# A change to a kernel

A Trainium2 kernel in Tile for eight cores. Each change is traced through the code before it is run; then its result is given, and at the end why.

## The inputs

From the reference program:

~~~python
D_MODEL = 1024
BATCH = 1
SEQ = 1024
DEPTH = 1
D_HEAD = 64
A_WIDTH = D_MODEL // 4
B_HEADS = (D_MODEL // 2) // D_HEAD
B_WIDTH = B_HEADS * D_HEAD
C_WIDTH = D_MODEL // 4
D_MIX = A_WIDTH + B_WIDTH + C_WIDTH
SPLIT_SIZES = (A_WIDTH, A_WIDTH, A_WIDTH,
               B_WIDTH, B_WIDTH, B_WIDTH,
               C_WIDTH, C_WIDTH)
IN_COLS = sum(SPLIT_SIZES)
DILATED_BRANCHES = ((128, 1), (512, 4), (2048, 16))
BLK = 128
NUM_BUCKETS = 32
MAX_DISTANCE = 2048
SHORT_CONV = 3
CONFORMER_CONV = 31
FFN_CONV = 3
D_FF = ((8 * D_MODEL // 3 + 127) // 128) * 128
EPS = 1e-6
NEG = -1e30
kernel_name = 'hybrid_shortconv_dilatedattn_conformer_trunk'
_drawn_inputs = setup_float32
def setup_float32(seed: int = 0) -> dict:
    key = jax.random.key(0)
    ks = jax.random.split(key, 20)
    f32 = jnp.float32
    def nrm(k, shape, scale):
        return jax.random.normal(k, shape, f32) * scale
    return {
        'x': nrm(ks[0], (BATCH, SEQ, D_MODEL), 1.0),
        'norm_mix_g': 1.0 + nrm(ks[1], (DEPTH, D_MODEL), 0.02),
        'w_in': nrm(ks[2], (DEPTH, D_MODEL, IN_COLS), D_MODEL ** -0.5),
        'conv_a_w': nrm(ks[3], (DEPTH, SHORT_CONV, A_WIDTH), SHORT_CONV ** -0.5),
        'conv_c_w': nrm(ks[4], (DEPTH, CONFORMER_CONV, C_WIDTH), CONFORMER_CONV ** -0.5),
        'conv_c_b': nrm(ks[5], (DEPTH, C_WIDTH), 0.02),
        'ln_c_g': 1.0 + nrm(ks[6], (DEPTH, C_WIDTH), 0.02),
        'ln_c_b': nrm(ks[7], (DEPTH, C_WIDTH), 0.02),
        'out_norm_g': 1.0 + nrm(ks[8], (DEPTH, D_MIX), 0.02),
        'w_out': nrm(ks[9], (DEPTH, D_MIX, D_MODEL), D_MIX ** -0.5),
        'norm_ffn_g': 1.0 + nrm(ks[10], (DEPTH, D_MODEL), 0.02),
        'w_up': nrm(ks[11], (DEPTH, D_MODEL, 2 * D_FF), D_MODEL ** -0.5),
        'conv_f_w': nrm(ks[12], (DEPTH, FFN_CONV, 2 * D_FF), FFN_CONV ** -0.5),
        'w_down': nrm(ks[13], (DEPTH, D_FF, D_MODEL), D_FF ** -0.5),
        'rel_bias': nrm(ks[14], (NUM_BUCKETS, B_HEADS), 0.5),
        'final_g': 1.0 + nrm(ks[15], (D_MODEL,), 0.02),
    }
def setup_float32(seed=0):
    import zlib
    import numpy as np
    out = dict(_drawn_inputs(seed))
    spreads = {}
    factors = {'conv_c_b': 3.675,
     'ln_c_g': 5.919,
     'ln_c_b': 7.292,
     'out_norm_g': 3.947,
     'norm_ffn_g': 5.157,
     'final_g': 2.867}
    for name, (base, spread) in spreads.items():
        noise = np.random.default_rng([zlib.crc32(name.encode()), seed]).standard_normal(out[name].shape)
        drawn = base * np.exp(spread * noise) if base else spread * noise
        out[name] = __import__('jax').numpy.asarray(drawn.astype(out[name].dtype))
    for name, factor in factors.items():
        out[name] = (out[name] * factor).astype(out[name].dtype)
    return out
def setup_inputs():
    return {k: jnp.asarray(v).astype(jnp.bfloat16) for k, v in setup_float32(0).items()}
~~~

## The kernel

This version passes the check below. Parts that the changes do not touch are left out, as marked.

~~~python
import math
import ml_dtypes
import numpy as np
import concourse.bass as bass
import concourse.tile as tile
from concourse import mybir
BF = mybir.dt.bfloat16
F32 = mybir.dt.float32
AF = mybir.ActivationFunctionType
ALU = mybir.AluOpType
AX = mybir.AxisListType
NEG = -1e30
EPS = 1e-6
S = 1024
D = 1024
DFF = 2816
L1, L3 = 383, 255
def input_shard_spec():
    return {}
def _bucket(dist):
    d = np.maximum(dist, 1).astype(np.float32)
    large = 16 + (np.log(d / np.float32(16)) / np.float32(math.log(128.0)) * np.float32(16)).astype(np.int32)
    large = np.minimum(large, 31)
    return np.where(dist < 16, dist, large)
# ... lines 25 to 46 left out
    ident = np.eye(128, dtype=np.float32)
# ... lines 48 to 59 left out
def kernel(tc, ins, outs):
# ... lines 61 to 63 left out
    w_in = ins["w_in"][0].rearrange("(k p) n -> p k n", p=128)
# ... lines 65 to 75 left out
    scr = nc.dram_tensor("c_scr", [1, ohw], BF)
# ... lines 77 to 79 left out
    with ExitStack() as st:
# ... lines 81 to 84 left out
        early = early_cm.enter_context(tc.sbuf_pool(name="early", bufs=1))
        def PS(shape, dt=F32, name="ps"):
            return psum.tile(shape, dt, name=name, tag="ps")
        MS = mybir.EngineType
        ms1 = ExitStack()
        ms1.enter_context(tc.manual_schedule(engines={MS.PE, MS.Activation, MS.DVE, MS.Pool, MS.SP}))
        rb = pool.tile([33, 1], BF, name="rb")
        nc.vector.memset(rb[32:33, :], 1.0)
        xts = []
        xT = early.tile([128, 8, 32 + S], BF, name="xT")
        vec = early.tile([70, 128], BF, name="vec")
        vecb = early.tile([24, 128], BF, name="vecb")
        cfl = pool.tile([44, 3, 128], BF, name="cf")
        gb8 = early.tile([8, 64], BF, name="gb8")
        VO = {}
        rows = [0, 0]
        def vrow(eng, which, nm, src, n):
            t = (vec, vecb)[which]
            r = rows[which]
            eng.dma_start(out=t[r : r + n, :], in_=src)
            VO[nm] = (which, r)
            rows[which] += n
        wqkv = early.tile([128, 8, 192], BF, name="wqkv")
        oht = early.tile([33, ohw], BF, name="oht")
        idn = pool.tile([128, 384], BF, name="idn")
        cst = early.tile([128, 1548], BF, name="cst")
        nc.scalar.dma_start(out=oht[:], in_=oh_t[:, :])
        nc.scalar.dma_start(out=idn[:], in_=cst_t[:, 0:384])
        ident = idn[:, 0:128]
# ... lines 114 to 121 left out
        def load_x(i):
            xt = early.tile([128, D], BF, name="xt", tag="xt", bufs=8)
            nc.sync.dma_start(out=xt[:], in_=x[128 * i : 128 * i + 128, :])
            xts.append(xt)
        load_x(0)
        nc.sync.dma_start(out=rb[0:32, :], in_=ins["rel_bias"][:, bass.ds(pid, 1)])
        for i in range(1, 4):
            load_x(i)
        for j in range(3):
            nc.sync.dma_start(
                out=wqkv[:, :, 64 * j : 64 * j + 64],
                in_=w_in[:, :, bass.ds(pid * 64 + 768 + 512 * j, 64)],
            )
        for i in range(4, 8):
            load_x(i)
        hmask = pool.tile([128, 1], F32, name="hmask")
        nc.sync.dma_start(out=hmask[:], in_=hm_t[bass.ds(pid, 1), :].rearrange("a p -> p a"))
        Rr = early.tile([128, 32 + S], F32, name="Rr")
        ones = pool.tile([128, 4, 128], BF, name="ones")
# ... lines 141 to 144 left out
        one1 = pool.tile([128, 1], F32, name="one1")
        nc.vector.memset(one1[:], 1.0)
        nc.gpsimd.memset(xT[:, :, 0:32], 0.0)
        nc.gpsimd.memset(Rr[:, 0:32], 0.0)
        oT = [psacc.tile([128, 512], F32, name=f"oT{i}") for i in range(2)]
        def warm(n):
            for _ in range(n):
                nc.tensor.matmul(oT[0][:], lhsT=ones[:, 3, :], rhs=ones[:].rearrange("p a b -> p (a b)"), start=True, stop=True, skip_group_check=True)
        cmat = pool.tile([128, 2, 128], BF, name="cmat")
        nc.gpsimd.memset(cmat[:, 1, :], -1.0 / 256)
        mhalf = pool.tile([128, 4], F32, name="mhalf")
        nc.gpsimd.memset(mhalf[:], -0.5)
        warm(4)
        offs = np.cumsum([0] + [a.shape[1] for a in oh])
        nb = ohw // 128
        bp = PS([128, nb], name="bp")
        for b in range(nb):
            nc.tensor.matmul(bp[:, b : b + 1], lhsT=oht[:, 128 * b : 128 * b + 128], rhs=rb[:], start=True, stop=True)
        bvt = early.tile([128, nb], BF, name="bvt")
        nc.vector.tensor_copy(bvt[:], bp[:])
        bq = PS([nb, 128], BF, name="bq")
        nc.tensor.transpose(bq[:], bvt[:], ident)
        bvec = early.tile([nb, 128], BF, name="bvec")
        nc.vector.tensor_copy(bvec[:], bq[:])
        nc.gpsimd.dma_start(out=scr[:, :].rearrange("o (b p) -> (o b) p", p=128), in_=bvec[:])
        T12 = early.tile([128, 4, 256], BF, name="T12")
        T33 = early.tile([128, 2, 128], BF, name="T33")
        T1, TT1, T2, TT2 = (T12[:, i, :] for i in range(4))
        T3, TT3 = (T33[:, i, :] for i in range(2))
        w_c = early.tile([128, 8, 512], BF, name="w_c")
        w_a = early.tile([128, 8, 768], BF, name="w_a")
        for kk in range(2):
            nc.sync.dma_start(out=w_c[:, 4 * kk : 4 * kk + 4, :], in_=w_in[:, 4 * kk : 4 * kk + 4, 2304:2816])
            if kk == 0:
                nc.sync.dma_start(out=T12[:], in_=bass.AP(scr, 0, [[1, 128], [L1, 4], [1, 256]]))
                nc.sync.dma_start(out=T33[:], in_=bass.AP(scr, int(offs[4]), [[1, 128], [L3, 2], [1, 128]]))
        nc.sync.dma_start(out=cst[:], in_=cst_t[:, 384:1932])
        vrow(nc.sync, 1, "ca", ins["conv_a_w"][0].rearrange("j (h p) -> (j h) p", p=128), 6)
        vrow(nc.sync, 1, "cb", ins["conv_c_b"][0].rearrange("(h p) -> h p", p=128), 2)
        for kk in range(2):
            nc.sync.dma_start(out=w_a[:, 4 * kk : 4 * kk + 4, :], in_=w_in[:, 4 * kk : 4 * kk + 4, 0:768])
        vrow(nc.sync, 1, "lg", ins["ln_c_g"][0].rearrange("(h p) -> h p", p=128), 2)
        vrow(nc.sync, 1, "lb", ins["ln_c_b"][0].rearrange("(h p) -> h p", p=128), 2)
        nc.sync.dma_start(out=gb8[:], in_=ins["out_norm_g"][0, 256:768].rearrange("(h p) -> h p", p=64))
        dg = early.tile([128, 62, 128], BF, name="dg")
        P1 = early.tile([128, 8, 256], BF, name="P1")
        P2a = early.tile([128, 4, 256], BF, name="P2a")
        P2b = early.tile([128, 4, 128], BF, name="P2b")
        P3 = early.tile([128, 8, 128], BF, name="P3")
        qa = early.tile([65, S], BF, name="qa")
        ka = early.tile([65, S], BF, name="ka")
        vT = early.tile([64, S], BF, name="vT")
        dr = early.tile([65, 1024], BF, name="dr")
        num = early.tile([64, 1024], BF, name="num")
        Vb = []
        for b in range(3):
            vb = early.tile([128, 8, 128], BF, name=f"V{b}")
            nc.gpsimd.memset(vb[:, :, 64:128], 1.0)
            Vb.append(vb)
        nc.gpsimd.memset(ka[64:65, :], 1.0)
        woa = early.tile([128, 2, D], BF, name="woa")
        wob = early.tile([64, 8, D], BF, name="wob")
        woc = early.tile([128, 2, D], BF, name="woc")
        nc.sync.dma_start(out=wob[:], in_=w_out[256:768, :].rearrange("(k p) n -> p k n", p=64))
        vrow(nc.sync, 1, "goa", ins["out_norm_g"][0, 0:256].rearrange("(h p) -> h p", p=128), 2)
        vrow(nc.sync, 1, "goc", ins["out_norm_g"][0, 768:1024].rearrange("(h p) -> h p", p=128), 2)
        vrow(nc.sync, 1, "gf", ins["norm_ffn_g"][0].rearrange("(h p) -> h p", p=128), 8)
        nc.sync.dma_start(out=woa[:], in_=w_out[0:256, :].rearrange("(k p) n -> p k n", p=128))
        nc.sync.dma_start(out=woc[:], in_=w_out[768:1024, :].rearrange("(k p) n -> p k n", p=128))
        nc.sync.dma_start(out=cfl[:], in_=ins["conv_f_w"][0].rearrange("j (m p) -> m j p", p=128))
        wup01 = pool.tile([128, 2, 8, 2, 256], BF, name="wup01", tag="gather")
        wup = []
        def load_wup(t, c):
            for hf in range(2):
                o = hf * DFF + 256 * c
                nc.sync.dma_start(out=t[:, :, hf, :], in_=w_up[:, :, o : o + 256])
            wup.append(t)
        for c in range(2):
            load_wup(wup01[:, c], c)
        vecT = [pool.tile([128, 70], F32, name="vecT"), pool.tile([128, 24], F32, name="vecTb")]
        def vtrans(which):
            n = rows[which]
            vps = PS([128, n], BF, name="vps")
            nc.tensor.transpose(vps[:], (vec, vecb)[which][0:n, :], ident[0:n, 0:n])
            nc.vector.tensor_copy(vecT[which][:, 0:n], vps[:])
        def V(nm, i=0):
            w, r = VO[nm]
            return vecT[w][:, r + i : r + i + 1]
        ss = pool.tile([128, 8], F32, name="ss")
        rs = pool.tile([128, 8], F32, name="rs")
        rsb = pool.tile([128, 2, 8], BF, name="rsb")
        junk = early.tile([128, D], BF, name="junk")
        def xtile(i):
            tp = PS([128, 8, 128], BF, name="tp")
            for k in range(8):
                nc.tensor.transpose(tp[:, k, :], xts[i][:, 128 * k : 128 * k + 128], ident)
            nc.scalar.activation(junk[:], xts[i][:], AF.Square, accum_out=ss[:, i : i + 1])
            nc.vector.tensor_copy(xT[:, :, 32 + 128 * i : 160 + 128 * i], tp[:])
        def rstd(n):
            g = slice(4 * n, 4 * n + 4)
            nc.gpsimd.tensor_scalar(rs[:, g], ss[:, g], 1.0 / D, EPS, op0=ALU.mult, op1=ALU.add)
            nc.gpsimd.tensor_tensor(rs[:, g], rs[:, g], mhalf[:], op=ALU.pow)
            nc.gpsimd.tensor_copy(rsb[:, 0, g], rs[:, g])
            nc.gpsimd.tensor_tensor(rsb[:, 1, g], rs[:, g], rsb[:, 0, g], op=ALU.subtract)
        def rows_of_rstd(n):
            rp = PS([128, 4, 128], name="rrp")
            for j in range(4):
                for w in range(2):
                    nc.tensor.matmul(
                        rp[:, j, :],
                        lhsT=rsb[:, w, 4 * n + j : 4 * n + j + 1].to_broadcast([128, 128]),
                        rhs=ident,
                        start=(w == 0),
                        stop=(w == 1),
                    )
            return lambda: nc.scalar.copy(Rr[:, 32 + 512 * n : 544 + 512 * n], rp[:].rearrange("p j q -> p (j q)"))
        zps, zvs = {}, {}
        def zqk(n):
            xs = slice(32 + 512 * n, 544 + 512 * n)
            zps[n] = PS([128, 512], name="zqk")
            for k in range(8):
                nc.tensor.matmul(zps[n][:], lhsT=wqkv[:, k, 0:128], rhs=xT[:, k, xs], start=(k == 0), stop=(k == 7))
        def zv(n):
            xs = slice(32 + 512 * n, 544 + 512 * n)
            zvs[n] = PS([64, 512], name="zv")
            for k in range(8):
                nc.tensor.matmul(zvs[n][:], lhsT=wqkv[:, k, 128:192], rhs=xT[:, k, xs], start=(k == 0), stop=(k == 7))
        def evac(n):
            sl = slice(512 * n, 512 * n + 512)
            xs = slice(32 + 512 * n, 544 + 512 * n)
            nc.vector.scalar_tensor_tensor(qa[0:64, sl], zps[n][0:64, :], 0.125, Rr[0:64, xs], op0=ALU.mult, op1=ALU.mult)
            nc.vector.tensor_tensor(ka[0:64, sl], zps[n][64:128, :], Rr[64:128, xs], op=ALU.mult)
        def evacv(n):
            sl = slice(512 * n, 512 * n + 512)
            xs = slice(32 + 512 * n, 544 + 512 * n)
            nc.vector.tensor_tensor(vT[:, sl], zvs[n][:], Rr[0:64, xs], op=ALU.mult)
        xtile(0)
        vtrans(0)
        nc.vector.tensor_scalar(cmat[:, 0, :], ident, -1.0 / 256, None, op0=ALU.add)
        for i in range(1, 4):
            xtile(i)
        for k in range(8):
            nc.vector.tensor_scalar(wqkv[:, k, :], wqkv[:, k, :], V("g_mix", k), None, op0=ALU.mult)
        dga = 0
        def dgs(n):
            nonlocal dga
            for i in range(dga, dga + n):
                h, j = i // 31, i % 31
                nc.gpsimd.tensor_scalar(dg[:, 2 * j + h, :], ident, V("cc", 2 * j + h), 0.5, op0=ALU.mult, op1=ALU.mult)
            dga += n
        dgs(9)
        rstd(0)
        dgs(8)
        warm(3)
        zqk(0)
        rrp0 = rows_of_rstd(0)
        for i in range(4, 8):
            xtile(i)
        rrp0()
        rstd(1)
        dgs(45)
        zv(0)
        rrp1 = rows_of_rstd(1)
        rrp1()
        evac(0)
        evacv(0)
        zqk(1)
        zv(1)
        pact = nc.scalar.partition_id() * 128
        pdve = nc.vector.partition_id() * 128
        hTo = early.tile([128, 8, 160], BF, name="hTo")
        xTo = pool.tile([128, 8, 130], BF, name="xTo")
        for k in range(8):
            nc.scalar.activation(hTo[:, k, :], xT[:, k, bass.ds(pact, 160)], AF.Copy, scale=V("g_mix", k))
        evac(1)
        def own():
            ro = pool.tile([128, 160], BF, name="ro")
            nc.vector.tensor_copy(ro[:], Rr[:, bass.ds(pdve, 160)])
            nc.vector.tensor_tensor(hTo[:], hTo[:], ro[:].unsqueeze(1).to_broadcast([128, 8, 160]), op=ALU.mult)
            nc.vector.tensor_copy(xTo[:], xT[:, :, bass.ds(pdve + 30, 130)])
        def vtrans3(b):
            vp = PS([128, 8, 64], BF, name="vp")
            for i in range(8):
                if b == 0:
                    src = vT[:, 128 * i : 128 * i + 128]
                elif b == 1:
                    r, n = i // 2, i % 2
                    src = vT[:, 512 * n + r : 512 * n + 512 : 4]
                else:
                    src = vT[:, i : 1024 : 8]
                nc.tensor.transpose(vp[:, i, :], src, ident[0:64, 0:64])
            nc.scalar.copy(Vb[b][:, :, 0:64], vp[:])
        u = pool.tile([128, 2, 160], BF, name="u")
        def cproj(h):
            cp = PS([128, 2, 160], name="cp")
            for j in (1, 0):
                for k in range(8):
                    c = 256 * j + 128 * h
                    nc.tensor.matmul(cp[:, j, :], lhsT=w_c[:, k, c : c + 128], rhs=hTo[:, k, :], start=(k == 0), stop=(k == 7))
            th = pool.tile([128, 160], F32, name=f"sig{h}")
            nc.scalar.activation(th[:], cp[:, 1, :], AF.Tanh, scale=0.5)
            return lambda: nc.vector.scalar_tensor_tensor(u[:, h, :], th[:], 1.0, cp[:, 0, :], op0=ALU.add, op1=ALU.mult)
        asb = pool.tile([128, 2, 3, 132], BF, name="asb")
        aps = {}
        def aproj(h, js):
            if js[0] == 0:
                aps[h] = PS([128, 3, 132], name="ap")
            ap = aps[h]
            for j in js:
                c = 256 * j + 128 * h
                for k in range(8):
                    nc.tensor.matmul(ap[:, j, :], lhsT=w_a[:, k, c : c + 128], rhs=hTo[:, k, 28:160], start=(k == 0), stop=(k == 7))
            if js[-1] == 2:
                nc.scalar.copy(asb[:, h, :, :], ap[:])
        q64, k64 = qa[0:64, :], ka[0:64, :]
        q4 = q64.rearrange("p (s r) -> p r s", r=4)
        k4 = k64.rearrange("p (s r) -> p r s", r=4)
        q8 = q64.rearrange("p (s r) -> p r s", r=8)
        k8 = k64.rearrange("p (s r) -> p r s", r=8)
        m1 = pool.tile([128, 8], BF, name="m1")
        m2 = pool.tile([128, 2, 4], BF, name="m2")
        m3 = pool.tile([128, 8], BF, name="m3")
        def score(dst, q, k, bias):
            nc.tensor.matmul(dst, lhsT=q, rhs=k, start=True, stop=False)
            nc.tensor.matmul(dst, lhsT=flip, rhs=bias, start=False, stop=True)
        def rmax(dst, src):
            nc.vector.tensor_reduce(dst, src, axis=AX.X, op=ALU.max)
        def qb(n):
            return q64[:, 128 * n : 128 * n + 128]
        def g1(n):
            sp = PS([128, 2, 256], name="sp")
            for j in range(2):
                score(sp[:, j, :], qb(n + j), k64[:, 128 * (n + j - 1) : 128 * (n + j + 1)], T1)
            rmax(m1[:, n : n + 2], sp[:])
        def g1e():
            sp = PS([128, 512], name="sp")
            score(sp[:, 0:256], qb(7), k64[:, 768:1024], T1)
            score(sp[:, 256:384], qb(0), k64[:, 0:128], T1[:, 128:256])
            rmax(m1[:, 7:8], sp[:, 0:256])
            rmax(m1[:, 0:1], sp[:, 256:384])
        def g2(rr):
            sp = PS([128, 2, 256], name="sp")
            for j in range(2):
                r = 2 * rr + j
                score(sp[:, j, :], q4[:, r, 128:256], k4[:, r, :], T2)
            rmax(m2[:, 1, 2 * rr : 2 * rr + 2], sp[:])
        def g2e():
            sp = PS([128, 4, 128], name="sp")
            for r in range(4):
                score(sp[:, r, :], q4[:, r, 0:128], k4[:, r, 0:128], T2[:, 128:256])
            rmax(m2[:, 0, :], sp[:])
        def g3(h):
            sp = PS([128, 4, 128], name="sp")
            for j in range(4):
                i = 4 * h + j
                score(sp[:, j, :], q8[:, i, :], k8[:, i, :], T3)
            rmax(m3[:, 4 * h : 4 * h + 4], sp[:])
        uc = pool.tile([128, 2, 130], BF, name="uc")
        cps = []
        def conv(h, lo, hi):
            if lo == 0:
                cps.append(PS([128, 130], name="cvp"))
            for j in range(lo, hi):
                nc.tensor.matmul(cps[h][:], lhsT=dg[:, 2 * j + h, :], rhs=u[:, h, j : j + 130], start=(j == 0), stop=(j == 30))
            if hi == 31:
                nc.vector.tensor_scalar(uc[:, h, :], cps[h][:], V("cb", h), None, op0=ALU.add)
        own()
        g2(0)
        g2(1)
        evacv(1)
        u0 = cproj(0)
        g2e()
        X2 = pool.tile([128, 4, 2, 4], BF, name="X2")
        nc.vector.tensor_tensor(
            X2[:],
            m2[:].rearrange("p n r -> p r n").unsqueeze(3).to_broadcast([128, 4, 2, 4]),
            mk2.unsqueeze(1).unsqueeze(1).to_broadcast([128, 4, 2, 4]),
            op=ALU.mult,
        )
        u1 = cproj(1)
        u0()
        g3(0)
        u1()
        g3(1)
        X3 = pool.tile([128, 8, 8], BF, name="X3")
        nc.vector.tensor_tensor(
            X3[:],
            m3[:].unsqueeze(2).to_broadcast([128, 8, 8]),
            mk3.unsqueeze(1).to_broadcast([128, 8, 8]),
            op=ALU.mult,
        )
        conv(0, 0, 8)
        g1(1)
        conv(0, 8, 16)
        g1(3)
        conv(0, 16, 24)
        g1(5)
        g1e()
# ... lines 443 to 449 left out
        mj = pool.tile([128, 8], BF, name="mj")
# ... lines 451 to 454 left out
        for n in range(2):
            for j in range(4):
# ... lines 457 to 462 left out
                )
        nc.vector.tensor_copy(qa[64:65, 0:512], rp[0][64:65, :])
        nc.scalar.copy(qa[64:65, 512:1024], rp[1][64:65, :])
        for b in range(3):
            vtrans3(b)
        conv(1, 6, 31)
        gbps = PS([64, 8], BF, name="gbps")
        nc.tensor.transpose(gbps[:], gb8[:], ident[0:8, 0:8])
        gbT = pool.tile([64, 8], F32, name="gbT")
        nc.vector.tensor_copy(gbT[:], gbps[:])
        for h in range(8):
            nc.vector.tensor_scalar(wob[:, h, :], wob[:, h, :], gbT[:, h : h + 1], None, op0=ALU.mult)
        ya = pool.tile([128, 2, 130], BF, name="ya")
        yaf = pool.tile([128, 2, 130], F32, name="yaf")
        def apath(h):
            ah = pool.tile([128, 132], F32, name=f"ah{h}")
            nc.vector.tensor_tensor(ah[:], asb[:, h, 2, :], asb[:, h, 0, :], op=ALU.mult)
            ta = pool.tile([128, 130], F32, name=f"ta{h}")
            nc.vector.tensor_scalar(ta[:], ah[:, 0:130], V("ca", h), None, op0=ALU.mult)
            for j in (1, 2):
                nc.vector.scalar_tensor_tensor(ta[:], ah[:, j : j + 130], V("ca", 2 * j + h), ta[:], op0=ALU.mult, op1=ALU.add)
            nc.vector.tensor_tensor(yaf[:, h, :], asb[:, h, 1, 2:132], ta[:], op=ALU.mult)
        qf4 = qa[:].rearrange("p (s r) -> p r s", r=4)
        kf4 = ka[:].rearrange("p (s r) -> p r s", r=4)
        qf8 = qa[:].rearrange("p (s r) -> p r s", r=8)
        kf8 = ka[:].rearrange("p (s r) -> p r s", r=8)
        onec = pool.tile([128, 3], BF, name="onec")
        nc.vector.memset(onec[:, 0:1], 1.0 / 256)
        nc.vector.memset(onec[:, 1:2], 1.0 / 512)
        nc.vector.memset(onec[:, 2:3], 1.0 / 1024)
        mid = pool.tile([2, 2], BF, name="mid")
        nc.vector.tensor_scalar(mid[:], ident[0:2, 0:2], hmask[0:2, :], None, op0=ALU.mult)
        def row_rstd(nm, sq, n, col, kp=128, halo=None):
            st_ = PS([128, 2], name=nm + "s")
            for c, t in ((0, 2), (1, 0)):
                for h in range(n):
                    nc.tensor.matmul(st_[:, c : c + 1], lhsT=sq[:, h, t : t + 128], rhs=onec[0:kp, col : col + 1], start=(h == 0), stop=(h == n - 1))
            yield
            sb_ = pool.tile([128, 2], F32, name=nm + "b")
            nc.vector.tensor_scalar(sb_[:], st_[:], EPS, None, op0=ALU.add)
            r_ = pool.tile([128, 2], BF, name=nm + "r")
            nc.gpsimd.tensor_tensor(r_[:], sb_[:], mhalf[:, 0:2], op=ALU.pow)
            yield
            rp_ = PS([128, 130], name=nm + "p")
            nc.tensor.matmul(rp_[:, 2:130], lhsT=r_[:, 0:1].to_broadcast([128, 128]), rhs=ident, start=True, stop=True)
            nc.tensor.matmul(rp_[:, 0:2], lhsT=r_[0:2, 1:2].to_broadcast([2, 128]), rhs=halo if halo is not None else ident[0:2, 0:2], start=True, stop=True)
            yield rp_
        def cpath():
# ... lines 511 to 514 left out
            dc = pool.tile([128, 2, 130], F32, name="dc")
            nc.vector.tensor_copy(dc[:], cen[:])
            sq2 = pool.tile([128, 2, 130], BF, name="sq2")
            nc.vector.tensor_tensor(sq2[:], dc[:], dc[:], op=ALU.mult)
            yield
            r = row_rstd("rc", sq2, 2, 0)
            next(r)
            next(r)
            yield
            rc = next(r)
            du = pool.tile([128, 2, 130], F32, name="du")
            for h in range(2):
                nc.vector.scalar_tensor_tensor(du[:, h, :], dc[:, h, :], V("lg", h), rc[:], op0=ALU.mult, op1=ALU.mult)
            for h in range(2):
                nc.vector.tensor_scalar(du[:, h, :], du[:, h, :], V("lb", h), None, op0=ALU.add)
            ec = pool.tile([128, 2, 130], F32, name="ec")
            nc.scalar.activation(ec[:], du[:], AF.Tanh, scale=0.5)
            nc.vector.tensor_scalar(ec[:], ec[:], 0.5, 0.5, op0=ALU.mult, op1=ALU.add)
            nc.vector.tensor_tensor(du[:], ec[:], du[:], op=ALU.mult)
            sqc = pool.tile([128, 2, 130], BF, name="sqc")
# ... lines 535 to 544 left out
        yc = pool.tile([128, 2, 130], BF, name="yc")
        cgen = cpath()
        first = [True, True]
        def pv(bank, dst, v, p, last=False):
            nc.tensor.matmul(dst, lhsT=v, rhs=p, start=first[bank], stop=last, skip_group_check=True)
            first[bank] = False
        o4 = [t[:].rearrange("p (s r) -> p r s", r=4) for t in oT]
        o8 = [t[:].rearrange("p (s r) -> p r s", r=8) for t in oT]
        def s1(kk):
            sp = PS([128, 2, 256], name="sp")
            for j in range(2):
                kb = 2 * kk + j
                w = 256 if kb < 7 else 128
                score(sp[:, j, 0:w], ka[:, 128 * kb : 128 * kb + 128], qa[:, 128 * kb : 128 * kb + w], TT1[:, 0:w])
            if kk < 3:
                nc.scalar.activation(P1[:, 2 * kk : 2 * kk + 2, :], sp[:], AF.Exp)
            else:
                nc.scalar.activation(P1[:, 6, :], sp[:, 0, :], AF.Exp)
                nc.scalar.activation(P1[:, 7, 0:128], sp[:, 1, 0:128], AF.Exp)
        def v1(kk):
            for kb in (2 * kk, 2 * kk + 1):
                for j in range(2 if kb < 7 else 1):
                    q = kb + j
                    pv(q // 4, oT[q // 4][:, 128 * (q % 4) : 128 * (q % 4) + 128], Vb[0][:, kb, :], P1[:, kb, 128 * j : 128 * j + 128])
        def s2(rr):
            sp = PS([128, 2, 256], name="sp")
            for j in range(2):
                r = 2 * rr + j
                score(sp[:, j, :], kf4[:, r, 0:128], qf4[:, r, :], TT2)
            nc.scalar.activation(P2a[:, 2 * rr : 2 * rr + 2, :], sp[:], AF.Exp)
        def v2(rr):
            for r in (2 * rr, 2 * rr + 1):
                pv(0, o4[0][:, r, :], Vb[1][:, 2 * r, :], P2a[:, r, 0:128])
                pv(1, o4[1][:, r, :], Vb[1][:, 2 * r, :], P2a[:, r, 128:256])
        def s2b():
            sp = PS([128, 4, 128], name="sp")
            for r in range(4):
                score(sp[:, r, :], kf4[:, r, 128:256], qf4[:, r, 128:256], TT2[:, 0:128])
            nc.scalar.activation(P2b[:], sp[:], AF.Exp)
        def v2b():
            for r in range(4):
                pv(1, o4[1][:, r, :], Vb[1][:, 2 * r + 1, :], P2b[:, r, :])
        def s3(h):
            sp = PS([128, 4, 128], name="sp")
            for j in range(4):
                i = 4 * h + j
                score(sp[:, j, :], kf8[:, i, :], qf8[:, i, :], TT3)
            nc.scalar.activation(P3[:, 4 * h : 4 * h + 4, :], sp[:], AF.Exp)
        def v3(h):
            for bk in range(2):
                for i in range(4 * h, 4 * h + 4):
                    pv(bk, o8[bk][:, i, :], Vb[2][:, i, :], P3[:, i, 64 * bk : 64 * bk + 64], last=(i == 7))
        ev = [(s1, v1, 0), (s1, v1, 1), (s1, v1, 2), (s1, v1, 3), (s2, v2, 0), (s2, v2, 1), (lambda _: s2b(), lambda _: v2b(), 0), (s3, v3, 0), (s3, v3, 1)]
        for i, (a, _, k) in enumerate(ev):
            a(k)
            if i >= 2:
                ev[i - 2][1](ev[i - 2][2])
            if i in (1, 4, 7):
                next(cgen)
        for _, b, k in ev[-2:]:
            b(k)
        gate = pool.tile([64, 2], BF, name="gate")
        ysend = pool.tile([64, 8, 130], BF, name="ysend")
        yrecv = pool.tile([64, 8, 130], BF, name="yrecv")
        nc.vector.memset(ysend[:, 0, 0:2], 0.0)
        rdb = pool.tile([128, 8], BF, name="rdb")
        dps = PS([128, 8], name="dps")
        nc.vector.tensor_copy(dr[64:65, 0:512], oT[0][64:65, :])
        nc.scalar.copy(dr[64:65, 512:1024], oT[1][64:65, :])
        nc.scalar.copy(num[:, 0:512], oT[0][0:64, :])
        nc.vector.tensor_copy(num[:, 512:1024], oT[1][0:64, :])
        next(cgen)
        aproj(0, [0])
        for bk in range(2):
            for j in range(4):
                n = 4 * bk + j
                nc.tensor.matmul(dps[:, n : n + 1], lhsT=dr[64:65, 128 * n : 128 * n + 128], rhs=ones[64:65, 3, 0:1], start=True, stop=True)
        with nc.allow_low_precision("the product is rounded to bf16"):
            nc.vector.reciprocal(rdb[:], dps[:])
        aproj(0, [1])
        for bk in range(2):
            rps = PS([64, 4, 128], name="rps")
            for j in range(4):
                n = 4 * bk + j
                nc.tensor.matmul(rps[:, j, :], lhsT=rdb[:, n : n + 1].to_broadcast([128, 64]), rhs=ident, start=True, stop=True)
            nc.vector.tensor_tensor(
                ysend[:, 4 * bk : 4 * bk + 4, 2:130],
                rps[:],
                num[:, 512 * bk : 512 * bk + 512].rearrange("p (s t) -> p s t", s=4),
                op=ALU.mult,
            )
        nc.vector.tensor_copy(ysend[:, 1:8, 0:2], ysend[:, 0:7, 128:130])
        groups = [list(range(8))]
        with tc.collective(replica_groups=groups, shared_outs=[yrecv[:]], sems=1) as cc:
            (recv,) = cc.sems
            inc = cc.remote_dma_broadcast_einops(yrecv[:], ysend[:], remote_sem=recv, rearrange="R p S f -> S p R f")
            cc.wait_inc(recv, inc, acquire=[yrecv[:]])
        ones256, ones512, ones1024 = ones[:, 0, :], ones[:, 1, :], ones[:, 2, :]
        def colsum(dst, lhsT, rhs3, n):
            for h in range(n):
                nc.tensor.matmul(dst, lhsT=lhsT, rhs=rhs3[:, h, :], start=(h == 0), stop=(h == n - 1))
        aproj(0, [2])
        apath(0)
        aproj(1, [0, 1, 2])
        apath(1)
        next(cgen)
        sq3 = pool.tile([128, 2, 130], BF, name="sq3")
        nc.vector.tensor_tensor(sq3[:], yaf[:], yaf[:], op=ALU.mult)
        cfps = PS([128, 3, 64], BF, name="cfps")
        for j in range(3):
            nc.tensor.transpose(cfps[:, j, 0:44], cfl[:, j, :], ident[0:44, 0:44])
        cfT = pool.tile([128, 3, 44], F32, name="cfT")
        nc.scalar.copy(cfT[:], cfps[:, :, 0:44])
        ra = row_rstd("ra", sq3, 2, 0)
        next(ra)
        next(ra)
        sqb = pool.tile([64, 8, 130], BF, name="sqb", tag="sq")
        nc.vector.tensor_tensor(sqb[:], yrecv[:], yrecv[:], op=ALU.mult)
        rap = next(ra)
        for h in range(2):
            nc.vector.scalar_tensor_tensor(ya[:, h, :], yaf[:, h, :], V("goa", h), rap[:], op0=ALU.mult, op1=ALU.mult)
        rbg = row_rstd("rb", sqb, 8, 1, kp=64)
        next(rbg)
        next(rbg)
        def mslices(m0):
            nm = min(3, 8 - m0)
            return nm, slice(m0, m0 + nm), [slice(128 * m, 128 * m + 128) for m in range(m0, m0 + nm)]
        x2b = pool.tile([128, 8, 130], F32, name="x2p")
        x2T = pool.tile([128, 8, 130], BF, name="x2T")
        sqf = pool.tile([128, 8, 130], BF, name="sqf", tag="sq")
        xg = pool.tile([128, 8, 130], BF, name="xg")
        rbn = pool.tile([128, 130], F32, name="rbn")
        for m0 in (0, 3, 6):
            nm, mt, mc = mslices(m0)
            op = PS([128, nm, 130], name="op")
            for j in range(nm):
                for h in range(8):
                    nc.tensor.matmul(op[:, j, :], lhsT=wob[:, h, mc[j]], rhs=yrecv[:, h, :], start=(h == 0), stop=(h == 7))
            if m0 == 0:
                rb_ = next(rbg)
                nc.scalar.copy(rbn[:], rb_[:])
            nc.vector.tensor_tensor(x2b[:, mt, :], op[:], rbn[:].unsqueeze(1).to_broadcast([128, nm, 130]), op=ALU.mult)
            nc.vector.tensor_tensor(x2b[:, mt, :], x2b[:, mt, :], xTo[:, mt, :], op=ALU.add)
        for m0 in (0, 3, 6):
            nm, mt, mc = mslices(m0)
            op = PS([128, nm, 130], name="op")
            for j in range(nm):
                for h in range(2):
                    nc.tensor.matmul(op[:, j, :], lhsT=woc[:, h, mc[j]], rhs=yc[:, h, :], start=(h == 0), stop=False)
                for h in range(2):
                    nc.tensor.matmul(op[:, j, :], lhsT=woa[:, h, mc[j]], rhs=ya[:, h, :], start=False, stop=(h == 1))
            nc.vector.tensor_tensor(x2T[:, mt, :], op[:], x2b[:, mt, :], op=ALU.add)
            nc.vector.tensor_tensor(sqf[:, mt, :], x2T[:, mt, :], x2T[:, mt, :], op=ALU.mult)
            for j in range(nm):
                nc.scalar.mul(xg[:, m0 + j, :], x2T[:, m0 + j, :], V("gf", m0 + j))
        early_cm.close()
        late = st.enter_context(tc.sbuf_pool(name="late", bufs=1, reuse_waits="tile"))
        for c in range(2, 11):
            t = late.tile([128, 8, 2, 256], BF, name=f"wup{c}")
            if c == 4:
                nc.sync.dma_start(out=gate[:], in_=ysend[:, 1, 0:2])
            load_wup(t, c)
        wdn = []
        for c in range(11):
            t = late.tile([128, 2, D], BF, name=f"wdn{c}")
            nc.sync.dma_start(out=t[:], in_=w_down[:, 2 * c : 2 * c + 2, :])
            wdn.append(t)
        gfin = late.tile([128, D], BF, name="gfin")
        nc.sync.dma_start(out=gfin[:], in_=ins["final_g"][:].unsqueeze(0).to_broadcast([128, D]))
        rfg = row_rstd("rf", sqf, 8, 2, halo=mid[:])
        next(rfg)
        next(rfg)
        rf = next(rfg)
        h2T = pool.tile([128, 8, 130], BF, name="h2T")
        for h in range(2):
# ... lines 720 to 722 left out
        gT = late.tile([128, 22, 128], BF, name="gT")
        dn = [psacc.tile([128, 512], F32, name=f"oT{i}") for i in range(2)]
# ... lines 725 to 735 left out
        def down(m):
            for h in range(2):
                nc.tensor.matmul(
                    dn[h][:],
                    lhsT=gT[:, m, :],
                    rhs=wdn[m // 2][:, m % 2, 512 * h : 512 * h + 512],
                    start=False,
                    stop=(m == 21),
                    skip_group_check=True,
                )
        for m in range(22):
            up = PS([128, 2, 130], name="up")
            cv = []
            for j in range(2):
# ... lines 750 to 752 left out
                t = wk.tile([128, 128], F32, name=f"t{j}", tag=f"t{j}")
# ... lines 754 to 759 left out
            sg = wk.tile([128, 128], F32, name="sg", tag="sg")
# ... lines 761 to 766 left out
        fs = pool.tile([128, 4], F32, name="fs")
        jk = late.tile([128, 512], BF, name="jk")
# ... lines 769 to 773 left out
        ob = late.tile([128, D], BF, name="ob")
# ... lines 775 to 778 left out
        oall = pool.tile([128, 8, D], BF, name="oall", tag="gather")
# ... lines 780 to 785 left out
~~~

## The check

Each version is built for the chip and then run in the instruction-level simulator with its race detector on. The run must end, and the outputs must be finite and agree with the reference within bounds. A version can fail by a data race, a semaphore race, a deadlock, NaN or inf, wrong values, a read of memory that it has not written, or a refusal by the build. The simulator fills memory that was never written with NaN and refuses most reads of bytes that still belong to an earlier tile. Tile gives a tile its slot at its first write; tiles of one tag take their slots in the order in which the code first writes them, while other ready work may be reordered; a deadlock over slots is found when the kernel is built.

## Change 1, to the kernel above

~~~diff
--- before.py
+++ after.py
@@ -150,6 +150,33 @@
         def warm(n):
             for _ in range(n):
                 nc.tensor.matmul(oT[0][:], lhsT=ones[:, 3, :], rhs=ones[:].rearrange("p a b -> p (a b)"), start=True, stop=True, skip_group_check=True)
+        w_c = early.tile([128, 8, 512], BF, name="w_c")
+        w_a = early.tile([128, 8, 768], BF, name="w_a")
+        dg = early.tile([128, 62, 128], BF, name="dg")
+        P1 = early.tile([128, 8, 256], BF, name="P1")
+        P2a = early.tile([128, 4, 256], BF, name="P2a")
+        P2b = early.tile([128, 4, 128], BF, name="P2b")
+        P3 = early.tile([128, 8, 128], BF, name="P3")
+        qa = early.tile([65, S], BF, name="qa")
+        ka = early.tile([65, S], BF, name="ka")
+        vT = early.tile([64, S], BF, name="vT")
+        dr = early.tile([65, 1024], BF, name="dr")
+        num = early.tile([64, 1024], BF, name="num")
+        Vb = []
+        for b in range(3):
+            vb = early.tile([128, 8, 128], BF, name=f"V{b}")
+            nc.vector.memset(vb[:, :, 64:128], 1.0)
+            Vb.append(vb)
+        nc.vector.memset(ka[64:65, :], 1.0)
+        nc.vector.memset(qa[64:65, :], 0.0)
+        onec = pool.tile([128, 3], BF, name="onec")
+        nc.vector.memset(onec[:, 0:1], 1.0 / 256)
+        nc.vector.memset(onec[:, 1:2], 1.0 / 512)
+        nc.vector.memset(onec[:, 2:3], 1.0 / 1024)
+        gate = pool.tile([64, 2], BF, name="gate")
+        ysend = pool.tile([64, 8, 130], BF, name="ysend")
+        yrecv = pool.tile([64, 8, 130], BF, name="yrecv")
+        nc.vector.memset(ysend[:, 0, 0:2], 0.0)
         cmat = pool.tile([128, 2, 128], BF, name="cmat")
         nc.gpsimd.memset(cmat[:, 1, :], -1.0 / 256)
         mhalf = pool.tile([128, 4], F32, name="mhalf")
@@ -171,8 +198,6 @@
         T33 = early.tile([128, 2, 128], BF, name="T33")
         T1, TT1, T2, TT2 = (T12[:, i, :] for i in range(4))
         T3, TT3 = (T33[:, i, :] for i in range(2))
-        w_c = early.tile([128, 8, 512], BF, name="w_c")
-        w_a = early.tile([128, 8, 768], BF, name="w_a")
         for kk in range(2):
             nc.sync.dma_start(out=w_c[:, 4 * kk : 4 * kk + 4, :], in_=w_in[:, 4 * kk : 4 * kk + 4, 2304:2816])
             if kk == 0:
@@ -181,27 +206,9 @@
         nc.sync.dma_start(out=cst[:], in_=cst_t[:, 384:1932])
         vrow(nc.sync, 1, "ca", ins["conv_a_w"][0].rearrange("j (h p) -> (j h) p", p=128), 6)
         vrow(nc.sync, 1, "cb", ins["conv_c_b"][0].rearrange("(h p) -> h p", p=128), 2)
-        for kk in range(2):
-            nc.sync.dma_start(out=w_a[:, 4 * kk : 4 * kk + 4, :], in_=w_in[:, 4 * kk : 4 * kk + 4, 0:768])
         vrow(nc.sync, 1, "lg", ins["ln_c_g"][0].rearrange("(h p) -> h p", p=128), 2)
         vrow(nc.sync, 1, "lb", ins["ln_c_b"][0].rearrange("(h p) -> h p", p=128), 2)
         nc.sync.dma_start(out=gb8[:], in_=ins["out_norm_g"][0, 256:768].rearrange("(h p) -> h p", p=64))
-        dg = early.tile([128, 62, 128], BF, name="dg")
-        P1 = early.tile([128, 8, 256], BF, name="P1")
-        P2a = early.tile([128, 4, 256], BF, name="P2a")
-        P2b = early.tile([128, 4, 128], BF, name="P2b")
-        P3 = early.tile([128, 8, 128], BF, name="P3")
-        qa = early.tile([65, S], BF, name="qa")
-        ka = early.tile([65, S], BF, name="ka")
-        vT = early.tile([64, S], BF, name="vT")
-        dr = early.tile([65, 1024], BF, name="dr")
-        num = early.tile([64, 1024], BF, name="num")
-        Vb = []
-        for b in range(3):
-            vb = early.tile([128, 8, 128], BF, name=f"V{b}")
-            nc.gpsimd.memset(vb[:, :, 64:128], 1.0)
-            Vb.append(vb)
-        nc.gpsimd.memset(ka[64:65, :], 1.0)
         woa = early.tile([128, 2, D], BF, name="woa")
         wob = early.tile([64, 8, D], BF, name="wob")
         woc = early.tile([128, 2, D], BF, name="woc")
@@ -211,6 +218,8 @@
         vrow(nc.sync, 1, "gf", ins["norm_ffn_g"][0].rearrange("(h p) -> h p", p=128), 8)
         nc.sync.dma_start(out=woa[:], in_=w_out[0:256, :].rearrange("(k p) n -> p k n", p=128))
         nc.sync.dma_start(out=woc[:], in_=w_out[768:1024, :].rearrange("(k p) n -> p k n", p=128))
+        for kk in range(2):
+            nc.sync.dma_start(out=w_a[:, 4 * kk : 4 * kk + 4, :], in_=w_in[:, 4 * kk : 4 * kk + 4, 0:768])
         nc.sync.dma_start(out=cfl[:], in_=ins["conv_f_w"][0].rearrange("j (m p) -> m j p", p=128))
         wup01 = pool.tile([128, 2, 8, 2, 256], BF, name="wup01", tag="gather")
         wup = []
@@ -292,24 +301,22 @@
                 h, j = i // 31, i % 31
                 nc.gpsimd.tensor_scalar(dg[:, 2 * j + h, :], ident, V("cc", 2 * j + h), 0.5, op0=ALU.mult, op1=ALU.mult)
             dga += n
-        dgs(9)
+        dgs(5)
         rstd(0)
-        dgs(8)
-        warm(3)
+        dgs(10)
+        warm(2)
         zqk(0)
         rrp0 = rows_of_rstd(0)
         for i in range(4, 8):
             xtile(i)
         rrp0()
         rstd(1)
-        dgs(45)
-        zv(0)
+        dgs(47)
         rrp1 = rows_of_rstd(1)
         rrp1()
         evac(0)
-        evacv(0)
         zqk(1)
-        zv(1)
+        zv(0)
         pact = nc.scalar.partition_id() * 128
         pdve = nc.vector.partition_id() * 128
         hTo = early.tile([128, 8, 160], BF, name="hTo")
@@ -356,7 +363,7 @@
                     nc.tensor.matmul(ap[:, j, :], lhsT=w_a[:, k, c : c + 128], rhs=hTo[:, k, 28:160], start=(k == 0), stop=(k == 7))
             if js[-1] == 2:
                 nc.scalar.copy(asb[:, h, :, :], ap[:])
-        q64, k64 = qa[0:64, :], ka[0:64, :]
+        q64, k64 = qa[:], ka[:]
         q4 = q64.rearrange("p (s r) -> p r s", r=4)
         k4 = k64.rearrange("p (s r) -> p r s", r=4)
         q8 = q64.rearrange("p (s r) -> p r s", r=8)
@@ -410,9 +417,11 @@
                 nc.vector.tensor_scalar(uc[:, h, :], cps[h][:], V("cb", h), None, op0=ALU.add)
         own()
         g2(0)
+        evacv(0)
         g2(1)
+        zv(1)
+        u0 = cproj(0)
         evacv(1)
-        u0 = cproj(0)
         g2e()
         X2 = pool.tile([128, 4, 2, 4], BF, name="X2")
         nc.vector.tensor_tensor(
@@ -421,8 +430,16 @@
             mk2.unsqueeze(1).unsqueeze(1).to_broadcast([128, 4, 2, 4]),
             op=ALU.mult,
         )
+        gbps = PS([64, 8], BF, name="gbps")
+        nc.tensor.transpose(gbps[:], gb8[:], ident[0:8, 0:8])
+        gbT = pool.tile([64, 8], F32, name="gbT")
+        nc.vector.tensor_copy(gbT[:], gbps[:])
+        def wobg(h):
+            nc.scalar.mul(wob[:, h, :], wob[:, h, :], gbT[:, h : h + 1])
         u1 = cproj(1)
         u0()
+        wobg(0)
+        wobg(1)
         g3(0)
         u1()
         g3(1)
@@ -433,6 +450,8 @@
             mk3.unsqueeze(1).to_broadcast([128, 8, 8]),
             op=ALU.mult,
         )
+        for h in range(2, 6):
+            wobg(h)
         conv(0, 0, 8)
         g1(1)
         conv(0, 8, 16)
@@ -466,12 +485,6 @@
         for b in range(3):
             vtrans3(b)
         conv(1, 6, 31)
-        gbps = PS([64, 8], BF, name="gbps")
-        nc.tensor.transpose(gbps[:], gb8[:], ident[0:8, 0:8])
-        gbT = pool.tile([64, 8], F32, name="gbT")
-        nc.vector.tensor_copy(gbT[:], gbps[:])
-        for h in range(8):
-            nc.vector.tensor_scalar(wob[:, h, :], wob[:, h, :], gbT[:, h : h + 1], None, op0=ALU.mult)
         ya = pool.tile([128, 2, 130], BF, name="ya")
         yaf = pool.tile([128, 2, 130], F32, name="yaf")
         def apath(h):
@@ -486,10 +499,6 @@
         kf4 = ka[:].rearrange("p (s r) -> p r s", r=4)
         qf8 = qa[:].rearrange("p (s r) -> p r s", r=8)
         kf8 = ka[:].rearrange("p (s r) -> p r s", r=8)
-        onec = pool.tile([128, 3], BF, name="onec")
-        nc.vector.memset(onec[:, 0:1], 1.0 / 256)
-        nc.vector.memset(onec[:, 1:2], 1.0 / 512)
-        nc.vector.memset(onec[:, 2:3], 1.0 / 1024)
         mid = pool.tile([2, 2], BF, name="mid")
         nc.vector.tensor_scalar(mid[:], ident[0:2, 0:2], hmask[0:2, :], None, op0=ALU.mult)
         def row_rstd(nm, sq, n, col, kp=128, halo=None):
@@ -603,16 +612,14 @@
                 next(cgen)
         for _, b, k in ev[-2:]:
             b(k)
-        gate = pool.tile([64, 2], BF, name="gate")
-        ysend = pool.tile([64, 8, 130], BF, name="ysend")
-        yrecv = pool.tile([64, 8, 130], BF, name="yrecv")
-        nc.vector.memset(ysend[:, 0, 0:2], 0.0)
         rdb = pool.tile([128, 8], BF, name="rdb")
         dps = PS([128, 8], name="dps")
         nc.vector.tensor_copy(dr[64:65, 0:512], oT[0][64:65, :])
         nc.scalar.copy(dr[64:65, 512:1024], oT[1][64:65, :])
         nc.scalar.copy(num[:, 0:512], oT[0][0:64, :])
         nc.vector.tensor_copy(num[:, 512:1024], oT[1][0:64, :])
+        wobg(6)
+        wobg(7)
         next(cgen)
         aproj(0, [0])
         for bk in range(2):
@@ -643,37 +650,29 @@
         def colsum(dst, lhsT, rhs3, n):
             for h in range(n):
                 nc.tensor.matmul(dst, lhsT=lhsT, rhs=rhs3[:, h, :], start=(h == 0), stop=(h == n - 1))
-        aproj(0, [2])
-        apath(0)
-        aproj(1, [0, 1, 2])
-        apath(1)
-        next(cgen)
-        sq3 = pool.tile([128, 2, 130], BF, name="sq3")
-        nc.vector.tensor_tensor(sq3[:], yaf[:], yaf[:], op=ALU.mult)
-        cfps = PS([128, 3, 64], BF, name="cfps")
-        for j in range(3):
-            nc.tensor.transpose(cfps[:, j, 0:44], cfl[:, j, :], ident[0:44, 0:44])
-        cfT = pool.tile([128, 3, 44], F32, name="cfT")
-        nc.scalar.copy(cfT[:], cfps[:, :, 0:44])
-        ra = row_rstd("ra", sq3, 2, 0)
-        next(ra)
-        next(ra)
-        sqb = pool.tile([64, 8, 130], BF, name="sqb", tag="sq")
-        nc.vector.tensor_tensor(sqb[:], yrecv[:], yrecv[:], op=ALU.mult)
-        rap = next(ra)
-        for h in range(2):
-            nc.vector.scalar_tensor_tensor(ya[:, h, :], yaf[:, h, :], V("goa", h), rap[:], op0=ALU.mult, op1=ALU.mult)
-        rbg = row_rstd("rb", sqb, 8, 1, kp=64)
-        next(rbg)
-        next(rbg)
         def mslices(m0):
             nm = min(3, 8 - m0)
             return nm, slice(m0, m0 + nm), [slice(128 * m, 128 * m + 128) for m in range(m0, m0 + nm)]
         x2b = pool.tile([128, 8, 130], F32, name="x2p")
         x2T = pool.tile([128, 8, 130], BF, name="x2T")
-        sqf = pool.tile([128, 8, 130], BF, name="sqf", tag="sq")
+        sqf = pool.tile([128, 8, 130], BF, name="sqf")
         xg = pool.tile([128, 8, 130], BF, name="xg")
         rbn = pool.tile([128, 130], F32, name="rbn")
+        sqb = pool.tile([64, 8, 130], BF, name="sqb")
+        sq3 = pool.tile([128, 2, 130], BF, name="sq3")
+        cfT = pool.tile([128, 3, 44], F32, name="cfT")
+        aproj(0, [2])
+        apath(0)
+        aproj(1, [0, 1, 2])
+        cfps = PS([128, 3, 64], BF, name="cfps")
+        for j in range(3):
+            nc.tensor.transpose(cfps[:, j, 0:44], cfl[:, j, :], ident[0:44, 0:44])
+        nc.scalar.copy(cfT[:], cfps[:, :, 0:44])
+        next(cgen)
+        apath(1)
+        warm(5)
+        nc.vector.tensor_tensor(sqb[:], yrecv[:], yrecv[:], op=ALU.mult)
+        nc.vector.tensor_tensor(sq3[:], yaf[:], yaf[:], op=ALU.mult)
         for m0 in (0, 3, 6):
             nm, mt, mc = mslices(m0)
             op = PS([128, nm, 130], name="op")
@@ -681,8 +680,17 @@
                 for h in range(8):
                     nc.tensor.matmul(op[:, j, :], lhsT=wob[:, h, mc[j]], rhs=yrecv[:, h, :], start=(h == 0), stop=(h == 7))
             if m0 == 0:
+                rbg = row_rstd("rb", sqb, 8, 1, kp=64)
+                next(rbg)
+                next(rbg)
+                ra = row_rstd("ra", sq3, 2, 0)
+                next(ra)
+                next(ra)
                 rb_ = next(rbg)
                 nc.scalar.copy(rbn[:], rb_[:])
+                rap = next(ra)
+                for h in range(2):
+                    nc.vector.scalar_tensor_tensor(ya[:, h, :], yaf[:, h, :], V("goa", h), rap[:], op0=ALU.mult, op1=ALU.mult)
             nc.vector.tensor_tensor(x2b[:, mt, :], op[:], rbn[:].unsqueeze(1).to_broadcast([128, nm, 130]), op=ALU.mult)
             nc.vector.tensor_tensor(x2b[:, mt, :], x2b[:, mt, :], xTo[:, mt, :], op=ALU.add)
         for m0 in (0, 3, 6):
~~~

### Trace

1. The diff, hunk by hunk.
 - After `warm`: the tiles `w_c` to `num`, `Vb`, `onec`, `gate`, `ysend` and `yrecv` are declared earlier. The memsets of `Vb` and `ka[64:65]` move from Pool to DVE. `qa[64:65, :]` gains a memset to 0.
 - `w_a` loads move behind `woc` on the SP queue.
 - `dgs` goes from 9/8/45 to 5/10/47, and `warm(3)` becomes `warm(2)`. `zv(0)` and `zv(1)` move later, and so do `evacv(0)` and `evacv(1)`.
 - `q64, k64` become all 65 rows.
 - `gbps`/`gbT` move earlier. The `wob` scaling goes from DVE to ACT as `wobg(0..7)`.
 - After the collective: `sqb` and `sqf` lose the shared tag `sq`. `cfps` and `next(cgen)` precede `apath(1)`. `warm(5)` is new. `row_rstd` for `rb` and `ra` runs inside the first `op` trip.

2. Early memsets. Does any tile lose its writer? `Vb[b][:, :, 64:128]` gets 1.0 on DVE and columns 0:64 from `nc.scalar.copy(Vb[b][:, :, 0:64], vp[:])`. `ka` row 64 gets 1.0 and rows 0:64 come from `evac`. `onec` has its three columns. `ysend[:, 0, 0:2]` is zeroed before the later `ysend[:, 1:8, 0:2]` copy, which touches other columns. Starting at partition 64 is a quadrant start, in SBUF, on VectorE. Every name is declared before its first use, and each declaration occurs once.

3. Rows 64 of the max pass. `score(dst, q, k, bias)` now contracts 65 partitions. Row 64 of the lhsT is `qa[64:65]` = 0, and row 64 of the rhs is `ka[64:65]` = 1, so the added term is 0·1 = 0. Is row 64 written when `g2(0)` reads it? The memset over all 1024 columns is the first DVE write to `qa`, far above `evac(0)`, so no NaN enters. Could the later `nc.vector.tensor_copy(qa[64:65, 0:512], rp[0][64:65, :])` reach row 64 before a max-pass matmul reads it? It is traced after `g1e`, and Tile records the write-after-read on `qa`. The views `q4`, `k4`, `q8`, `k8` rearrange only the free dimension; `qb(7)` gives columns 896:1024 of 1024. Whether lines 443 to 462 use `q64` is not printed.

4. `dg` production. 5+10+47 = 62, as 9+8+45 = 62 before. Index 0 gives h=0, j=0, slot 0; index 31 gives h=1, j=0, slot 1; index 61 gives h=1, j=30, slot 61. All are traced before `conv(0, 0, 8)`. `rstd(0)` on Pool needs `ss` 0:4 from `xtile(0..3)`, all above; `dgs` needs only `ident` and `V("cc")`. No Pool instruction waits for a later PE one.

5. Order of `zv` and PSUM slots. The engines run in written order, so can a slot wait turn into a cycle? Live tags `ps`, by hand: `zqk(0)` and `rows_of_rstd(0)` hold two while `tp` for i=4..7 comes and goes; each `tp` is freed by a DVE copy that waits on nothing later, and this stretch is as before. `rrp1` is freed by ACT at once. `evac(0)` frees `zps[0]`. Then `zqk(1)` and `zv(0)` hold two. `evac(1)` frees the first; `g2(0)` adds one, `rmax` frees it, `evacv(0)` frees `zvs[0]`. `g2(1)`, `zv(1)` and `cproj(0)` make at most three; `evacv(1)` frees one; `g2e`, `gbps`, `cproj(1)` follow, with `cp` 0 held until `u0()`. The peak is about four and not above the unchanged peak of six. Operands of `evacv(0)` are `zvs[0]` and `Rr[0:64, 32:544]`, both written before. `vtrans3`, the first reader of `vT`, comes after both `evacv`s.

6. `wob` scaling on ACT. `nc.scalar.mul(wob[:, h, :], wob[:, h, :], gbT[:, h : h + 1])` has bf16 SBUF data and an fp32 `[64,1]` scale, the form also used by `nc.scalar.mul(xg...)`; the Trainium skill's ScalarE page gives scale as a per-partition pointer operand. Trips: h = 0, 1; then 2..5; then 6, 7. Each of eight runs once. `gbT` comes from DVE after the `gbps` transpose, and `gb8` from SP. Can ACT stall on the `wob` load while SP needs ACT? Ahead of the `wob` load the SP queue waits on `T12`/`T33` through `scr`, whose chain is the ACT loads of `oht` and `idn`, PE, DVE and the Pool DMA before it, none after `wobg(0)`. The readers, `lhsT=wob[:, h, mc[j]]`, follow all eight.

7. `w_a` moved. Its first reader is `aproj(0, [0])`, far later; SP issues both halves before `cfl`. Tile tracks the DMA write, so a late load only stalls PE. `vrow` call order is unchanged, so row numbers in `VO` stay.

8. `warm(5)` after the collective. It overwrites all of `oT[0]`, 128×512 fp32, one bank. Who still needs that bank? `dr[64:65, 0:512]` (DVE) and `num[:, 0:512]` (ACT) read it earlier in the code, so the matmul carries write-after-read waits on both. `pv` is finished. `dn[0]` takes the name `oT0` later, after the release that now follows `warm(5)`. The seeding lines 725 to 735 are left out; `down` uses `start=False`, and both `pv` and `warm` leave bits set over all columns, so the inherited state is alike.

9. The tail. `cgen` gets three nexts in the `ev` loop, one, then one: five, as before. Moving the last before `apath(1)` changes only neighbours; part of `cpath` is not printed. `sqb` reads `yrecv` after `cc.wait_inc(... acquire=[yrecv[:]])`. In trip m0=0, PE does `op`, then the `rb` sums from `sqb`, then the `ra` sums from `sq3`; DVE wrote both above. `sb_`, Pool `pow`, the `rp_` matmuls, `rbn` on ACT, then `ya`, then `x2b`: each consumer follows its producer. Live PSUM is `op`, two `st_`, then two `rp_`: at most five if none were freed, and each `st_` is freed by its `sb_` before a `rp_` is written. `ya` is written before the `woa` matmuls. At m0=6, `nm`=2 and slice 6:8, as before.

10. Space. Splitting `sq` adds 8·130·2 = 2080 bytes; `sqf` and `sqb` no longer share. Printed `early` tiles come to about 142,500 bytes per partition, taking `ohw` near 2048, and printed `pool` tiles to about 57,000 with the addition, of which 16,384 is `gather`. The sum is near 199,500 of the about 208 KiB usable by the Trainium skill's SBUF page. Lines are left out of the print, so the total cannot be closed; about 13,000 bytes stand for any hidden tiles. `late` needs about 129,500, less than `early`.

11. Weighing. No printed line gives a fault. The riskiest new access is the row-64 operand in `score`, closed by `nc.vector.memset(qa[64:65, :], 0.0)`; the next is `warm(5)` on `oT[0]`, closed by the tracked reads into `dr` and `num`. What remains open is hidden space use and the hidden lines. The forecast is a pass.

Verdict before the run: it passes the check (chance of passing: 87 in 100).

### Result

The version passed the check.

## Why change 1 passed

A near version read memory that it had not written, or went out of bounds:

~~~text
concourse.bass_interp.WorkerFailure: Worker process crashed during simulation: 1 (exit code 1), 2 (exit code 1), 3 (exit code 1), 4 (exit code 1), 5 (exit code 1), 6 (exit code 1), 7 (exit code 1), 8 (exit code 1)
Worker 1 raised RuntimeError: Attempt to read data for sbuf tensor ss_250 (id: 59) accessed memory that's uninitialized
(The other workers' errors are in this exception's `raised`, and on stderr.)
~~~

From that version to this one:

~~~diff
--- before.py
+++ after.py
@@ -305,6 +305,4 @@
         rstd(0)
         dgs(10)
-        rstd(1)
-        dgs(47)
         warm(2)
         zqk(0)
@@ -313,4 +311,6 @@
             xtile(i)
         rrp0()
+        rstd(1)
+        dgs(47)
         rrp1 = rows_of_rstd(1)
         rrp1()
~~~

The near version's break is in the `dgs`/`rstd` stretch. `rstd(1)` takes `g = slice(4, 8)`, and its first Pool instruction reads `ss[:, g]`. Columns 4 to 7 are written only by `nc.scalar.activation(junk[:], xts[i][:], AF.Square, accum_out=ss[:, i : i + 1])` inside `for i in range(4, 8): xtile(i)`. In the passing version that loop stands before `rrp0()` and `rstd(1)`, so the four writes are recorded first and Tile makes the Pool read wait for them.

The near version calls `rstd(1)` and `dgs(47)` right after `dgs(10)`, above `warm(2)` and above that loop. Only columns 0 to 3 have a writer by then. The dependency tracker goes by earlier accesses, so no wait on the four later writes can exist. The message names a read of `ss_250` that is uninitialized; it gives neither columns nor instruction, but the repair moves only `rstd(1)` and `dgs(47)`, and of these only the first `tensor_scalar` of `rstd(1)` reads `ss`.

The deciding rule, a read is ordered only behind writes that the code issues before it, comes from the code and Tile's dependency tracking; the message confirms it. `dgs(47)` needs only `ident` and `V("cc")`, so its move alone is not what fails (not run).

The trace in hindsight. The forecast was right. Step 4 came closest: it checked that "`rstd(0)` on Pool needs `ss` 0:4", with all writers above, but never made the same check for `rstd(1)` and columns 4 to 7, the place where the near version broke. Its `dg` count holds: 5+10+47 = 62.

Step 5's "unchanged peak of six" is a guess, as neither the pool's slot count nor all the code that takes slots is printed. Step 10's fit rests on hidden tiles, and step 9 on a partly hidden `cpath`. Step 8 rests on left-out seeding lines. The pass settles those doubts for the checker: space, slots, `warm(5)` on `oT[0]` and the row-64 operand all held. It shows nothing of the chip.

To carry over. When work for a second half is moved among interleaved engine streams, check for each call with a changed place, here `rstd(n)`, that the code issues every writer of its exact column slice before it, not only the writers of the tile's first half.
